# A change to a kernel

A Trainium2 kernel in Tile. Each change is traced through the code before it is run; then its result is given, and at the end why.

## The inputs

From the reference program:

~~~python
D_MODEL = 1024
BATCH = 1
SEQ = 256
DEPTH = 2
DEEPNORM_ALPHA = (2 * DEPTH) ** 0.25
DEEPNORM_BETA = (8 * DEPTH) ** -0.25
LN_EPS = 1e-5
ROPE_THETA = 500000.0
ROPE_FRACTION = 4
RWKV_HEAD_DIM = 64
RWKV_DIM = D_MODEL // 2
RWKV_HEADS = RWKV_DIM // RWKV_HEAD_DIM
DECAY_LORA = max(32, int(round(1.8 * D_MODEL ** 0.5 / 32)) * 32)
ICLR_LORA = max(32, int(round(1.8 * D_MODEL ** 0.5 / 32)) * 32)
GATE_LORA = max(32, int(round(0.6 * D_MODEL ** 0.8 / 32)) * 32)
RWKV_GN_EPS = 64e-5
RWKV_PROJ_COLS = 3 * RWKV_DIM + DECAY_LORA + ICLR_LORA + GATE_LORA
MOBA_HEAD_DIM = 128
MOBA_WIDTH = D_MODEL - RWKV_DIM
MOBA_HEADS = MOBA_WIDTH // MOBA_HEAD_DIM
MOBA_BLOCK = 256
MOBA_TOPK = 3
MOBA_Q_CHUNK = 16
AB_IN_COLS = RWKV_PROJ_COLS + 3 * MOBA_WIDTH
AB_OUT_COLS = RWKV_DIM + MOBA_WIDTH
DIL_PAIRS = ((128, 1), (512, 4), (2048, 16))
DIL_GROUPS = len(DIL_PAIRS)
DIL_HEAD_DIM = 128
DIL_HEADS = D_MODEL // DIL_HEAD_DIM
C_WIDTH = DIL_HEADS * DIL_HEAD_DIM
def setup_inputs(seed: int = 0) -> dict:
    key = jax.random.key(seed)
    ks = iter(jax.random.split(key, 24))
    f32 = jnp.float32
    nrm = lambda shape, scale: jax.random.normal(next(ks), shape, f32) * scale
    D = D_MODEL
    NE = (DEPTH + 1) // 2
    NO = DEPTH // 2
    x = nrm((BATCH, SEQ, D), 1.0)
    ab_w_in = nrm((NE, D, AB_IN_COLS), D ** -0.5)
    ab_shift_mix = jax.random.uniform(next(ks), (NE, RWKV_PROJ_COLS), f32)
    ab_w0 = jax.random.uniform(next(ks), (NE, RWKV_DIM), f32, minval=-6.0, maxval=0.0)
    ab_w_up = nrm((NE, DECAY_LORA, RWKV_DIM), 0.5 * DECAY_LORA ** -0.5)
    ab_a0 = nrm((NE, RWKV_DIM), 0.1)
    ab_a_up = nrm((NE, ICLR_LORA, RWKV_DIM), 0.5 * ICLR_LORA ** -0.5)
    ab_g_up = nrm((NE, GATE_LORA, RWKV_DIM), GATE_LORA ** -0.5)
    ab_k_k = 0.85 + nrm((NE, RWKV_DIM), 0.02)
    ab_k_a = 1.0 + nrm((NE, RWKV_DIM), 0.02)
    ab_r_k = nrm((NE, RWKV_HEADS, RWKV_HEAD_DIM), 0.1)
    ab_lnx_g = 1.0 + nrm((NE, RWKV_DIM), 0.02)
    ab_lnx_b = nrm((NE, RWKV_DIM), 0.02)
    ab_w_out = nrm((NE, AB_OUT_COLS, D), DEEPNORM_BETA * AB_OUT_COLS ** -0.5)
    c_w_in = nrm((NO, D, C_IN_COLS), D ** -0.5)
    c_w_out = nrm((NO, C_WIDTH, D), DEEPNORM_BETA * C_WIDTH ** -0.5)
    ln1_g = 1.0 + nrm((DEPTH, D), 0.02)
    ln1_b = nrm((DEPTH, D), 0.02)
    mlp_w1 = nrm((DEPTH, D, MLP_HIDDEN), D ** -0.5)
    mlp_w2 = nrm((DEPTH, MLP_HIDDEN, D), DEEPNORM_BETA * MLP_HIDDEN ** -0.5)
    ln2_g = 1.0 + nrm((DEPTH, D), 0.02)
    ln2_b = nrm((DEPTH, D), 0.02)
    return {'x': x, 'ab_w_in': ab_w_in, 'ab_shift_mix': ab_shift_mix, 'ab_w0': ab_w0,
            'ab_w_up': ab_w_up, 'ab_a0': ab_a0, 'ab_a_up': ab_a_up, 'ab_g_up': ab_g_up,
            'ab_k_k': ab_k_k, 'ab_k_a': ab_k_a, 'ab_r_k': ab_r_k, 'ab_lnx_g': ab_lnx_g,
            'ab_lnx_b': ab_lnx_b, 'ab_w_out': ab_w_out, 'c_w_in': c_w_in, 'c_w_out': c_w_out,
            'ln1_g': ln1_g, 'ln1_b': ln1_b, 'mlp_w1': mlp_w1, 'mlp_w2': mlp_w2,
            'ln2_g': ln2_g, 'ln2_b': ln2_b}
def setup_inputs(seed=0):
    import zlib
    import numpy as np
    out = dict(_drawn_inputs(seed))
    spreads = {}
    factors = {'ab_w_up': 8.0,
     'ab_a0': 8.0,
     'ab_k_k': 64.0,
     'ab_k_a': 24.372,
     'ab_lnx_g': 27.475,
     'ab_lnx_b': 28.25}
    for name, (base, spread) in spreads.items():
        noise = np.random.default_rng([zlib.crc32(name.encode()), seed]).standard_normal(out[name].shape)
        drawn = base * np.exp(spread * noise) if base else spread * noise
        out[name] = __import__('jax').numpy.asarray(drawn.astype(out[name].dtype))
    for name, factor in factors.items():
        out[name] = (out[name] * factor).astype(out[name].dtype)
    return out
~~~

## The kernel

This version passes the check below. Parts that the changes do not touch are left out, as marked.

~~~python
import math
from contextlib import ExitStack
import numpy as np
import concourse.bass as bass
import concourse.tile as tile
from concourse import mybir
from concourse._compat import with_exitstack
from concourse.masks import make_identity
F32 = mybir.dt.float32
F32R = mybir.dt.float32r
U8 = mybir.dt.uint8
AF = mybir.ActivationFunctionType
ALU = mybir.AluOpType
AX = mybir.AxisListType
PSUM = bass.MemoryType.PSUM
P = 128
T = 256
D = 1024
KT = D // P
DEPTH = 2
ALPHA = (2 * DEPTH) ** 0.25
LN_EPS = 1e-5
GN_EPS = 64e-5
CW = 0.5 * math.exp(-0.5)
# ... lines 25 to 27 left out
SCALE = P ** -0.5
NEG = -1e30
RH = 8
MH = 4
DH = 8
NCHUNK = 211
NW1, NW2, NR, NR2 = 4, 4, 3, 3
NS4, NS2 = 11, 6
RIGHT = "right"
HS = 8 * (16 * P + 16)
NZ = 15
PC_MIX, PC_W0, PC_A0, PC_KK, PC_KA, PC_RK, PC_LG, PC_LB = 0, 15, 19, 23, 27, 31, 35, 39
NPAR = 43
class Stream:
    def __init__(self, nc, src, raws):
        self.nc, self.src, self.raws = nc, src, raws
        self.loaded, self.done, self.pos, self.rpos = 0, 0, 0, 0
        self.pairs, self.raw, self.hl = [], {}, {}
        self.on_pool, self.on_dve = set(), set()
    def add_pairs(self, pool, n):
        new = [(pool.tile([P, D], F32R, name=f"hi{len(self.pairs) + i}"), pool.tile([P, D], F32R, name=f"lo{len(self.pairs) + i}"))
               for i in range(n)]
        self.pairs = new + self.pairs[self.pos:] + self.pairs[:self.pos]
        self.pos = 0
    def add_raws(self, pool, n):
        k = len(self.raws)
        new = [pool.tile([P, D], F32, name=f"raw{k + i}") for i in range(n)]
        self.raws = new + self.raws[self.rpos:] + self.raws[:self.rpos]
        self.rpos = 0
    def load(self, upto):
        while self.loaded < min(upto, NCHUNK):
            i = self.loaded
            self.raw[i] = self.raws[self.rpos]
            self.rpos = (self.rpos + 1) % len(self.raws)
            self.nc.sync.dma_start(out=self.raw[i], in_=self.src[i])
            self.loaded += 1
    def split(self, i, hi, lo, cols):
        r = self.raw[i]
        if i in self.on_dve:
            self.nc.vector.tensor_copy(hi[:, cols], r[:, cols])
        else:
            self.nc.scalar.copy(hi[:, cols], r[:, cols])
        eng = self.nc.gpsimd if i in self.on_pool else self.nc.vector
        eng.tensor_tensor(lo[:, cols], r[:, cols], hi[:, cols].bitcast(F32), ALU.subtract)
    def place(self, i):
        self.hl[i] = self.pairs[self.pos]
        self.pos = (self.pos + 1) % len(self.pairs)
        return self.hl[i]
    def ahead(self, upto):
        while self.done <= min(upto, NCHUNK - 1):
            i = self.done
            self.load(i + 1)
            self.split(i, *self.place(i), slice(0, D))
            self.done += 1
            self.load(self.done + len(self.raws))
    def get(self, i, look):
        self.ahead(max(i, look))
        return self.hl[i]
@with_exitstack
def trunk(ctx: ExitStack, tc: tile.TileContext, w_all, x_nat, x_t, par_in, lora_in, gup2_in, ln_in,
          ropec_in, ropes_in, cmask_in, dmask_in, pmask_in, m16_in, bones_in, id16_in, bm16_in, bm2_in, out):
    nc = tc.nc
    MUL, ADD, SUB, MAX = ALU.mult, ALU.add, ALU.subtract, ALU.max
    pass
    const = ctx.enter_context(tc.tile_pool(name="const", bufs=1))
    psum = ctx.enter_context(tc.tile_pool(name="psum", bufs=1, space=PSUM))
    dram = ctx.enter_context(tc.tile_pool(name="scr", bufs=1, space=bass.MemoryType.DRAM))
    st = Stream(nc, w_all, [const.tile([P, D], F32, name=f"raw{i}") for i in range(NR)])
    st.add_pairs(const, NW1)
    cur = {"i": 0, "look": 1, "np": NW1}
    def nxt():
        i = cur["i"]
        cur["i"] += 1
        return st.get(i, i + cur["look"])
    banks = [psum.tile([P, 512], F32, name=f"bank{i}") for i in range(8)]
    free = list(banks)
    def bank(hold=False):
        b = free.pop(0)
        if not hold:
            free.append(b)
        return b
    def give(bs):
        free.extend(bs)
    def half(hf):
        return slice(hf * 512, hf * 512 + 512)
    def tok_s(tok):
        return slice(tok * P, tok * P + P)
    def v4(ap):
        return ap.rearrange("p (j t) -> p j t", j=4)
    def v8(ap):
        return ap.rearrange("p (j t) -> p j t", j=8)
    def c2(ap):
        return ap.rearrange("p (c t) -> p c t", c=2)
    xh = const.tile([P, KT, T], F32R, name="xh")
    xl = const.tile([P, KT, T], F32R, name="xl")
    par = const.tile([P, NPAR], F32, name="par")
# ... lines 124 to 126 left out
    ypool = tc.tile_pool(name="ypool", bufs=1, side=RIGHT)
    yp = ypool.__enter__()
    pha = tc.tile_pool(name="pha", bufs=1, reuse_waits="tile")
    pa = pha.__enter__()
    xst = [pa.tile([P, D], F32, tag="s4", name="xst", bufs=NS4).rearrange("p (q k t) -> p q k t", q=2, k=2) for _ in range(2)]
    xst = [xst[q // 2][:, q % 2] for q in range(4)]
    def x_part(q):
        ks = slice(2 * q, 2 * q + 2)
        nc.scalar.copy(xh[:, ks, :], xst[q])
        nc.vector.tensor_tensor(xl[:, ks, :], xst[q], xh[:, ks, :].bitcast(F32), SUB)
    warm = const.tile([P, 1], F32, name="warm")
    nc.vector.memset(warm, 0.0)
    nc.scalar.activation(warm, warm, AF.Exp)
    cold = pa.tile([P, T], F32, tag="t1", name="cold", bufs=4)
# ... lines 141 to 159 left out
    def wstat(ps, hl, parts=((0, KT),)):
        hi, lo = hl
        n = 0
        for k0, k1 in parts:
            for w, acts in ((hi, (xh, xl)), (lo, (xh,))):
                for k in range(k0, k1):
                    for a in acts:
                        nc.tensor.matmul(ps, w[:, k * P:(k + 1) * P], a[:, k, :], start=n == 0, stop=n == 3 * KT - 1)
                        n += 1
    def xstat(acc, ah, al, hl, cols, first, last):
        hi, lo = hl
        nc.tensor.matmul(acc, ah, hi[:, cols], start=first, stop=False)
        nc.tensor.matmul(acc, al, hi[:, cols], start=False, stop=False)
        nc.tensor.matmul(acc, ah, lo[:, cols], start=False, stop=last)
    ident = const.tile([P, P], F32, name="ident")
    make_identity(nc, ident)
    mhalf = const.tile([P, 1], F32, name="mhalf")
    nc.gpsimd.memset(mhalf, -0.5)
    def split_evac(ps, dh, dl):
        nc.scalar.copy(dh, ps)
        nc.vector.tensor_tensor(dl, ps, dh.bitcast(F32), SUB)
    def bload(pool, i, nm):
        t = pool.tile([P, D], F32, tag=nm, name=f"{nm}{i}")
        nc.sync.dma_start(out=t, in_=ln_in[i:i + 1, :].partition_broadcast(P))
        return t
    class LN:
        def __init__(self, pool, x, tok, accs, g, b, last):
            self.pool, self.x, self.tok, self.accs, self.g, self.b, self.last = pool, x, tok, accs, g, b, last
            self.u = pool.tile([P, D], F32, tag="u", name="u", bufs=2)
            self.st = pool.tile([P, 2, 6], F32, tag="st", name="st", bufs=2)
        def stats(self, hf):
            c = half(hf)
            with tc.high_priority():
                nc.vector.scalar_tensor_tensor(self.u[:, c], self.x[:, self.tok, c], ALPHA, self.accs[hf], MUL, ADD)
                nc.vector.bn_stats(self.st[:, hf, :], self.u[:, c])
        def norm(self):
            with tc.high_priority():
                self._norm()
        def _norm(self):
            mv = self.pool.tile([P, 2], F32, tag="mv", name="mv", bufs=2)
            rs = self.pool.tile([P, 1], F32, tag="rs", name="rs", bufs=2)
            nc.vector.bn_aggr(mv, self.st)
            nc.vector.tensor_scalar_add(rs, mv[:, 1:2], LN_EPS)
            nc.gpsimd.tensor_tensor(rs, rs, mhalf, ALU.pow)
            for hf in range(2):
                c = half(hf)
                nc.vector.scalar_tensor_tensor(self.u[:, c], self.u[:, c], mv[:, 0:1], self.g[:, c], SUB, MUL)
                nc.vector.scalar_tensor_tensor(self.x[:, self.tok, c], self.u[:, c], rs, self.b[:, c], MUL, ADD)
                if self.last:
                    nc.sync.dma_start(out=out[self.tok, :, c], in_=self.x[:, self.tok, c])
        def trans(self, hf):
            tp = bank()
            for j in range(4):
                k = hf * 4 + j
                nc.tensor.transpose(tp[:, j * P:(j + 1) * P], self.x[:, self.tok, k * P:(k + 1) * P], ident)
            ks, ts = slice(hf * 4, hf * 4 + 4), tok_s(self.tok)
            with tc.high_priority():
                split_evac(v4(tp), xh[:, ks, ts], xl[:, ks, ts])
    def tail(lnpool, x, accs, g, b, last, use, n0, ks, after, mid=None):
        n = len(ks)
        lns = [LN(lnpool, x, tok, accs[tok], g, b, last) for tok in range(2)]
        def mm(tok, j, hf):
            ah, al = use(ks[j], tok)
            xstat(accs[tok][hf], ah, al, st.hl[n0 + j], half(hf), False, j == n - 1)
# ... lines 224 to 260 left out
    def mlp(pool, lnpool, x, li, last, after):
        hs = {}
        def hpair(grp, pr):
            if (grp, pr) not in hs:
                hs[grp, pr] = (pool().tile([P, 512], F32R, tag="hh", name="hh", bufs=8),
                               pool().tile([P, 512], F32R, tag="hl", name="hl", bufs=8))
            return hs[grp, pr]
        def use(k, tok):
            h_h, h_l = hs[k // 8, k % 8 // 2]
            o = (k % 2) * T + tok * P
            return h_h[:, o:o + P], h_l[:, o:o + P]
        def up_tok(tok, outs):
            for hf in range(2):
                r = pool().tile([P, 512], F32, tag="r", name="r", bufs=2)
                s = pool().tile([P, 512], F32, tag="s", name="st", bufs=4)
                nc.scalar.activation(r, outs[tok][hf], AF.Relu)
                nc.vector.tensor_tensor(s, r, r, MUL)
                yield hf, s
        def up_trans(tok, hf, s):
            tp = bank()
            for j in range(4):
                nc.tensor.transpose(tp[:, j * P:(j + 1) * P], s[:, j * P:(j + 1) * P], ident)
            for p2 in range(2):
                h_h, h_l = hpair(0, hf * 2 + p2)
                d = [t.rearrange("p (q t) -> p q t", q=2)[:, :, tok_s(tok)] for t in (h_h, h_l)]
                split_evac(tp[:, p2 * T:p2 * T + T].rearrange("p (q t) -> p q t", q=2), *d)
        def first(ln):
            outs = [[bank(True) for _ in range(2)] for _ in range(2)]
            pend = []
            def done(tok):
                pend.extend((tok, hf, s) for hf, s in up_tok(tok, outs))
            by_token(outs, ln, done)
            for o in outs:
                give(o)
            return pend
        def rest(pend):
            def up(grp, pr):
                ps = bank()
                for q in range(2):
                    wstat(ps[:, q * T:(q + 1) * T], nxt())
                r = pool().tile([P, 512], F32, tag="r", name="r", bufs=2)
                s = pool().tile([P, 512], F32, tag="s", name="s", bufs=4)
                h_h, h_l = hpair(grp, pr)
                nc.scalar.activation(r, ps, AF.Relu)
                nc.scalar.activation(h_h, r, AF.Square)
                nc.vector.tensor_tensor(s, r, r, MUL)
                nc.vector.tensor_tensor(h_l, s, h_h.bitcast(F32), SUB)
            accs = [[bank(True) for hf in range(2)] for t in range(2)]
            def down(grp):
                for j in range(8):
                    hl = nxt()
                    for tok in range(2):
                        ah, al = use(grp * 8 + j, tok)
                        for hf in range(2):
                            xstat(accs[tok][hf], ah, al, hl, half(hf), grp == 0 and j == 0, False)
# ... lines 316 to 331 left out
    yh = [const.tile([P, 4, T], F32R, name=f"yh{i}") for i in range(2)]
    yl = [const.tile([P, 4, T], F32R, name=f"yl{i}") for i in range(2)]
    lora = pa.tile([P, 2, 512], F32, name="lora")
    nc.sync.dma_start(out=lora, in_=lora_in)
    bones = pa.tile([P, P], F32, name="bones")
    nc.sync.dma_start(out=bones, in_=bones_in)
    pmf = pa.tile([P, 4, P], F32, tag="s2", name="pmf", bufs=NS2)
    pmask = pa.tile([P, 4, P], U8, name="pmask")
    gup2 = pa.tile([P, 512], F32, name="gup2")
    m16 = pa.tile([P, P], F32, name="m16")
    bm16 = pa.tile([P, 8, 16], F32, name="bm16")
    bm2 = pa.tile([P, 2, 16], F32, name="bm2")
    X64s = [pa.tile([64, 8, 64], F32, name=f"X{c}") for c in range(2)]
    gT = pa.tile([P, 2, 16, 16], F32, name="gT")
    gI, gX = gT[:, 0], gT[:, 1]
    ropec = const.tile([32, 2, T], F32, name="ropec")
    ropes = const.tile([32, 2, T], F32, name="ropes")
    cmask = pa.tile([P, 384], F32, name="cmask")
    def consts():
        for t, src in ((pmf, pmask_in), (gI, id16_in), (gup2, gup2_in), (bm16, bm16_in), (bm2, bm2_in), (m16, m16_in),
                       (ropec, ropec_in), (ropes, ropes_in), (cmask, cmask_in)):
            nc.sync.dma_start(out=t, in_=src)
    cneg = const.tile([P, 1], F32, name="cneg")
    nc.gpsimd.memset(cneg, -CW)
    cpos = const.tile([P, 1], F32, name="cpos")
    nc.gpsimd.memset(cpos, CW)
    mkt = pa.tile([P, 8, 3, P], F32, name="mkt")
    om = const.tile([P, NZ], F32, name="om")
    nc.vector.tensor_scalar(om, par[:, PC_MIX:PC_MIX + NZ], -1.0, 1.0, MUL, ADD)
    hwa = const.tile([P, 8], F32, name="hwa")
    nc.vector.tensor_scalar_mul(hwa, par[:, PC_W0:PC_W0 + 8], 0.5)
    hka = const.tile([P, 4], F32, name="hka")
    nc.vector.tensor_scalar_mul(hka, par[:, PC_KA:PC_KA + 4], 0.5)
    oka = const.tile([P, 4], F32, name="oka")
    nc.vector.tensor_scalar(oka, hka, -1.0, 1.0, MUL, ADD)
    hkk = const.tile([P, 4], F32, name="hkk")
    nc.vector.tensor_scalar_mul(hkk, par[:, PC_KK:PC_KK + 4], 0.5)
    def pcol(c, i):
        return par[:, c + i:c + i + 1]
    def mixed(dst, ps, mt):
        nc.scalar.activation(dst, ps, AF.Copy, scale=om[:, mt:mt + 1])
        nc.vector.scalar_tensor_tensor(dst[:, 1:T], ps[:, 0:T - 1], pcol(PC_MIX, mt), dst[:, 1:T], MUL, ADD)
    def s4(name, dt=F32):
        return pa.tile([P, 1024], dt, tag="s4", name=name, bufs=NS4)
    def s2(name):
        return pa.tile([P, 512], F32, tag="s2", name=name, bufs=NS2)
    def t1(name):
        return pa.tile([P, T], F32, tag="t1", name=name, bufs=4)
    def rows(h):
        return slice((h % 2) * 64, (h % 2) * 64 + 64)
    def hs(h):
        return slice(h * 64, h * 64 + 64)
    def fs(f):
        return slice(f * P, f * P + P)
    def proj(mt, dst, parts=((0, KT),)):
        ps = bank()[:, 0:T]
        wstat(ps, nxt(), parts)
        mixed(dst, ps, mt)
    Pm, Pi, ath = v4(s4("Pm")), v4(s4("Pi")), v4(s4("ath"))
    zk, n2 = v4(s4("zk")), v4(s4("n2"))
    AR_ = [s4(f"AR{i}").rearrange("p (f c a t) -> p f c a t", f=2, c=2, a=2) for i in range(2)]
    Bt = s4("Bt").rearrange("p (f c t) -> p f c t", f=4, c=2)
    Kt = s4("Kt").rearrange("p (f c t) -> p f c t", f=4, c=2)
    km = v4(s4("km"))
    def AR(ft):
        return AR_[ft // 2][:, ft % 2]
    zwa = t1("zwa")
    wps, aps = [], []
    def lora_mm():
        wps.extend(bank(True) for i in range(2))
        aps.extend(bank(True) for i in range(2))
        for ft in range(4):
            for i, pp in enumerate((wps, aps)):
                r = slice(64 * i, 64 * i + 64)
                nc.tensor.matmul(pp[ft // 2][:, (ft % 2) * T:(ft % 2) * T + T], lora[r, 0, fs(ft)], zwa[r, :],
                                 start=True, stop=True)
    def decay(ft):
        cs = slice((ft % 2) * T, (ft % 2) * T + T)
        wth, dec, inv = t1("wth"), t1("dec"), t1("inv")
        nc.scalar.activation(wth, wps[ft // 2][:, cs], AF.Tanh, bias=hwa[:, ft:ft + 1], scale=0.5)
        nc.scalar.activation(dec, wth, AF.Exp, bias=cneg, scale=-CW)
        nc.scalar.activation(inv, wth, AF.Exp, bias=cpos, scale=CW)
        nc.scalar.activation(ath[:, ft, :], aps[ft // 2][:, cs], AF.Tanh, bias=hwa[:, 4 + ft:5 + ft], scale=0.5)
        for c in range(2):
            ts = tok_s(c)
            nc.vector.tensor_tensor_scan(Pm[:, ft, ts], dec[:, ts], dec[:, ts], E_C0, MUL, ALU.bypass)
            nc.vector.tensor_tensor_scan(Pi[:, ft, ts], inv[:, ts], inv[:, ts], E_MC0, MUL, ALU.bypass)
        nc.vector.tensor_tensor(wth, Pm[:, ft, :], Pi[:, ft, :], MUL)
        nc.vector.scalar_tensor_tensor(Pi[:, ft, :], wth, 2.0, Pi[:, ft, :], SUB, MUL)
    def ksq(ft):
        nc.scalar.activation(n2[:, ft, :], zk[:, ft, :], AF.Square, scale=pcol(PC_KK, ft))
    def knorm(pr):
        psn = bank()
        for q in range(2):
            nc.tensor.matmul(psn[:, q * T:(q + 1) * T], bones, n2[:, 2 * pr + q, :], start=True, stop=True)
        nc.vector.tensor_scalar_max(n2[:, 2 * pr:2 * pr + 2, :], psn.rearrange("p (q t) -> p q t", q=2), 1e-24)
    def knorm_end():
        nc.scalar.activation(n2, n2, AF.Ln)
        nc.scalar.activation(n2, n2, AF.Exp, scale=-0.5)
    def pre(ft):
        fac = t1("fac")
        nc.scalar.activation(fac, ath[:, ft, :], AF.Identity, bias=oka[:, ft:ft + 1], scale=hka[:, ft:ft + 1])
        nc.vector.scalar_tensor_tensor(Pi2(ft), ath[:, ft, :], 1.0, Pi[:, ft, :], ADD, MUL)
        nc.vector.tensor_tensor(km[:, ft, :], zk[:, ft, :], fac, MUL)
        nc.vector.tensor_tensor(Kt[:, ft], c2(km[:, ft, :]), c2(Pi[:, ft, :]), MUL)
    def Pi2(ft):
        return ath[:, ft, :]
    def post(ft):
        nc.vector.scalar_tensor_tensor(n2[:, ft, :], zk[:, ft, :], hkk[:, ft:ft + 1], n2[:, ft, :], MUL, MUL)
        kc, pc = c2(n2[:, ft, :]), c2(Pm[:, ft, :])
        nc.vector.tensor_tensor(Bt[:, ft], kc, c2(Pi2(ft)), MUL)
        nc.vector.scalar_tensor_tensor(AR(ft)[:, :, 0, 1:P], kc[:, :, 1:P], 2.0, pc[:, :, 0:P - 1], MUL, MUL)
        nc.vector.tensor_scalar_mul(AR(ft)[:, :, 0, 0:1], kc[:, :, 0:1], 2.0 * E_C0)
    def v_tok(pr):
        psv = bank()
        for c in range(2):
            for q in range(2):
                nc.tensor.transpose(psv[:, c * T + q * P:c * T + q * P + P], zv[:, 2 * pr + q, tok_s(c)], ident)
        nc.scalar.copy(vN[:, :, pr * T:(pr + 1) * T], c2(psv))
    abT = {}
    dA = dram.tile([16 * HS], F32, name="dA")
    dT = dram.tile([2, P * 256], F32, name="dT")
    def ab_mm(c):
        pss = [bank(), bank()]
        for j in range(4):
            for e in range(2):
                h = 2 * j + e
                nc.tensor.matmul(pss[e][:, fs(j)], Bt[rows(h), j, c, :], AR(j)[rows(h), c, 0, :], start=True, stop=True)
        for e in range(2):
            nc.vector.copy_predicated(abT[c][:, e * 4:e * 4 + 4, :], pmask[:, 3:4, :].to_broadcast([P, 4, P]), v4(pss[e]))
        dst = bass.AP(tensor=dA.tensor, offset=dA.offset + c * 8 * HS, ap=[[P, P], [HS, 8], [1, P]])
        nc.scalar.dma_start(out=dst, in_=abT[c])
    gA = pa.tile([P, 16, 16], F32, name="gA")
    gtmp = pa.tile([P, 256], F32, name="gtmp")
    def g_load():
        nc.sync.dma_start(out=gA, in_=bass.AP(tensor=dA.tensor, offset=dA.offset, ap=[[16 * P + 16, P], [P, 16], [1, 16]]))
    pend = pa.tile([P, 4, 1], F32, name="pend")
    def r_step(ft):
        nc.vector.scalar_tensor_tensor(AR(ft)[:, :, 1, :], c2(zr[:, ft, :]), -1.0, c2(Pm[:, ft, :]), MUL, MUL)
        nc.vector.scalar_tensor_tensor(km[:, ft, :], zr[:, ft, :], pcol(PC_RK, ft), km[:, ft, :], MUL, MUL)
    G2 = v4(yp.tile([P, 1024], F32, name="G2"))
    gate = v4(yp.tile([P, 1024], F32, name="gate"))
    def bonus(pr):
        psb = bank()
        for q in range(2):
            nc.tensor.matmul(psb[:, q * T:(q + 1) * T], bones, km[:, 2 * pr + q, :], start=True, stop=True)
        s = slice(2 * pr, 2 * pr + 2)
        nc.vector.tensor_tensor(G2[:, s, :], psb.rearrange("p (q t) -> p q t", q=2), zv[:, s, :], MUL)
    def mk_step(c, heads):
        for h in heads:
            ps = bank()
            nc.tensor.matmul(ps[:, 0:P], Bt[rows(h), h // 2, c, :], AR(h // 2)[rows(h), c, 1, :], start=True, stop=True)
            nc.tensor.matmul(ps[:, P:3 * P], Kt[rows(h), h // 2, c, :],
                             AR(h // 2)[rows(h), c].rearrange("p a t -> p (a t)"), start=True, stop=True)
            nc.vector.copy_predicated(mkt[:, h], pmask[:, 0:3, :], ps[:, 0:3 * P].rearrange("p (a t) -> p a t", a=3))
    def g_steps(j0, j1):
        for j in range(j0, j1):
            n, m = 15 - j, j + 1
            tmp = gtmp[:, 0:n * m].rearrange("p (a b) -> p a b", a=n)
            nc.vector.tensor_tensor(tmp, gA[:, j, j + 1:16].unsqueeze(2).to_broadcast([P, n, m]),
                                    gI[:, j:j + 1, 0:m].to_broadcast([P, n, m]), MUL)
            nc.vector.tensor_tensor(gI[:, j + 1:16, 0:m], gI[:, j + 1:16, 0:m], tmp, ADD)
    cT = pa.tile([P, 2, 16, 16], F32, name="cT")
    def g_back():
        nc.vector.tensor_copy(gX, gI.rearrange("p a b -> p b a"))
        for i in range(2):
            nc.sync.dma_start(out=dT[i].rearrange("(p n) -> p n", p=P), in_=gT[:, i].rearrange("p a b -> p (a b)"))
        for i in range(2):
            nc.sync.dma_start(out=cT[:, i], in_=bass.AP(tensor=dT.tensor, offset=dT.offset + i * P * 256,
                                                        ap=[[16, P], [2048, 16], [1, 16]]))
    zg = {}
    def sig(q):
        nc.scalar.activation(zg[q], zg[q], AF.Tanh, scale=0.5)
        nc.vector.tensor_scalar(zg[q], zg[q], 0.5, 0.5, MUL, ADD)
    def gate_step(pr):
        ps = bank()
        for q in range(2):
            o = ps[:, q * T:(q + 1) * T]
            nc.tensor.matmul(o, lora[:, 1, fs(2 * pr + q)], zg[0], start=True, stop=False)
            nc.tensor.matmul(o, gup2[:, fs(2 * pr + q)], zg[1], start=False, stop=True)
        s = slice(2 * pr, 2 * pr + 2)
        nc.scalar.copy(gate[:, s, :], ps.rearrange("p (q t) -> p q t", q=2))
        for ft in (2 * pr, 2 * pr + 1):
            nc.vector.scalar_tensor_tensor(G2[:, ft, :], G2[:, ft, :], pcol(PC_LB, ft), gate[:, ft, :], ADD, MUL)
    BK = []
    def bk_step(src):
        ps = bank()
        for ft in range(4):
            nc.tensor.transpose(ps[:, fs(ft)], src[:, ft, 0, :], ident)
        d = s2("bk")
        nc.scalar.copy(d, ps)
        BK.append(d)
    accv = []
    def mv_chunk(ch):
        if ch == 0:
            accv.extend(bank(True) for t in range(2))
        hl = nxt()
        for kk in range(2):
            k = ch * 2 + kk
            for tok in range(2):
                xstat(accv[tok], xh[:, k, tok_s(tok)], xl[:, k, tok_s(tok)], hl, half(kk), k == 0, k == KT - 1)
    def mv_end():
        for tok in range(2):
            nc.scalar.copy(vb[:, tok, :], accv[tok])
        give(accv)
    Tc, TT, Wc, X64 = {}, {}, {}, {}
    odd = [(slice(b, b + 32), slice(b + 32, b + 64)) for b in (0, 64)]
    a16s = {}
    def t_expand(c):
        Tc[c] = pa.tile([P, 8, 32], F32, tag="Tc", name="Tc", bufs=2)
        TT[c] = v8(s4(f"TT{c}"))
        nc.vector.tensor_tensor(Tc[c].rearrange("p h (u s) -> p h u s", u=2),
                                cT[:, 0, c * 8:c * 8 + 8, :].unsqueeze(2).to_broadcast([P, 8, 2, 16]),
                                bm2.unsqueeze(1).to_broadcast([P, 8, 2, 16]), MUL)
        nc.gpsimd.tensor_tensor(TT[c].rearrange("p h (b s) -> p h b s", b=8),
                                cT[:, 1, c * 8:c * 8 + 8, :].unsqueeze(2).to_broadcast([P, 8, 8, 16]),
                                bm16.unsqueeze(1).to_broadcast([P, 8, 8, 16]), MUL)
    def a16_step(c):
        for i in range(2):
            a = pa.tile([P, 4, P], F32, tag="a16", name="a16", bufs=2)
            nc.gpsimd.tensor_tensor(a, abT[c][:, 4 * i:4 * i + 4, :], m16.unsqueeze(1).to_broadcast([P, 4, P]), MUL)
            a16s[c, i] = a
    def w16(c):
        psW = bank()[:, 0:P].rearrange("p (h s) -> p h s", h=8)
        for h in range(8):
            nc.tensor.matmul(psW[:, h, :], a16s[c, h // 4][:, h % 4, :], Tc[c][:, h, 0:16], start=True, stop=True)
        Wc[c] = pa.tile([P, 8, 64], F32, tag="W", name="W", bufs=2)
        nc.scalar.copy(Wc[c][:, :, 0:16], psW)
    def t16(c):
        psT = bank()[:, 0:P].rearrange("p (h s) -> p h s", h=8)
        for h in range(8):
            nc.tensor.matmul(psT[:, h, :], TT[c][:, h, :], Wc[c][:, h, 0:16], start=True, stop=True)
        nc.vector.tensor_tensor(Tc[c][:, :, 0:16], Tc[c][:, :, 0:16], psT, ADD)
        for b in range(0, P, 32):
            nc.vector.transpose(TT[c][b:b + 32, :, b:b + 32], Tc[c][b:b + 32])
    def w32(c):
        psW = bank()[:, 0:T].rearrange("p (h s) -> p h s", h=8)
        for h in range(8):
            for lo_, hi_ in odd:
                nc.tensor.matmul(psW[hi_, h, :], abT[c][lo_, h, hi_], Tc[c][lo_, h, :], start=True, stop=True)
        for lo_, hi_ in odd:
            nc.scalar.copy(Wc[c][hi_, :, 0:32], psW[hi_])
        X = X64[c] = X64s[c]
        nc.gpsimd.tensor_copy(X[0:32, :, 0:32], Tc[c][0:32])
        nc.gpsimd.tensor_copy(X[32:64, :, 32:64], Tc[c][32:64])
    def t32(c):
        psT = bank()[:, 0:T].rearrange("p (h s) -> p h s", h=8)
        for h in range(8):
            for lo_, hi_ in odd:
                nc.tensor.matmul(psT[lo_, h, :], Wc[c][hi_, h, 0:32], TT[c][hi_, h, hi_], start=True, stop=True)
        for lo_, hi_ in odd:
            nc.vector.tensor_copy(TT[c][lo_, :, hi_], psT[lo_])
        nc.vector.transpose(X64[c][32:64, :, 0:32], TT[c][0:32, :, 32:64])
    def w64(c):
        psW = v8(bank())
        for h in range(8):
            nc.tensor.matmul(psW[64:128, h, :], abT[c][0:64, h, 64:128], X64[c][:, h, :], start=True, stop=True)
        nc.scalar.copy(Wc[c][64:128], psW[64:128])
    def t64(c):
        psT = v8(bank())
        for h in range(8):
            nc.tensor.matmul(psT[0:64, h, :], Wc[c][64:128, h, :], TT[c][64:128, h, 64:128], start=True, stop=True)
        nc.vector.tensor_copy(TT[c][0:64, :, 64:128], psT[0:64])
    RU = {}
    def r_mm(c):
        psR = bank()
        for h in range(8):
            if c == 1 and h % 2 == 0:
                nc.tensor.matmul(psR[:, fs(h // 2)], AR(h // 2)[:, 1, 0, :], S0[:, h // 2, :], start=True, stop=False)
            nc.tensor.matmul(psR[:, hs(h)], mkt[:, h, 1, :], vN[:, c, hs(h)], start=c == 0, stop=c == 0 or h % 2 == 1)
        RU["R", c] = s2(f"R{c}")
        nc.scalar.copy(RU["R", c], psR)
    def u_mm(c):
        R = RU["R", c]
        psU = bank()
        for h in range(8):
            nc.tensor.matmul(psU[:, hs(h)], TT[c][:, (h % 2) * 4 + h // 2, :], R[:, hs(h)], start=True, stop=True)
        RU["U", c] = s2(f"U{c}")
        nc.scalar.copy(RU["U", c], psU)
    def s_mm():
        U = RU["U", 0]
        psS = bank()
        for ft in range(4):
            nc.tensor.matmul(psS[:, fs(ft)], BK[0][:, fs(ft)], U[:, fs(ft)], start=True, stop=False)
            nc.tensor.matmul(psS[:, fs(ft)], BK[1][:, fs(ft)], vN[:, 0, fs(ft)], start=False, stop=True)
        for e in range(2):
            r = slice(64 * e, 64 * e + 64)
            nc.vector.tensor_tensor(S0[r, :, r], v4(psS)[r, :, r], pend[r].to_broadcast([64, 4, 64]), MUL)
    ys = {}
    def y_mm(c):
        U = RU["U", c]
        psY = bank()
        for h in range(8):
            if c == 1 and h % 2 == 0:
                nc.tensor.matmul(psY[:, fs(h // 2)], AR(h // 2)[:, 1, 1, :], S0[:, h // 2, :], start=True, stop=False)
            nc.tensor.matmul(psY[:, hs(h)], mkt[:, h, 2, :], vN[:, c, hs(h)], start=c == 0, stop=False)
            nc.tensor.matmul(psY[:, hs(h)], mkt[:, h, 0, :], U[:, hs(h)], start=False, stop=c == 0 or h % 2 == 1)
        y8 = v8(psY)
        mu = yp.tile([P, 8, 1], F32, tag="mu", name="mu", bufs=2)
        va = yp.tile([P, 8, 1], F32, tag="va", name="va", bufs=2)
        yc = yp.tile([P, 512], F32, tag="yc", name="yc", bufs=2)
        ysq = yp.tile([P, 512], F32, tag="ysq", name="ysq", bufs=2)
        ys[c] = yc, ysq
        nc.vector.tensor_reduce(mu, y8, AX.X, ADD)
        nc.vector.tensor_scalar_mul(mu, mu, -1.0 / 64.0)
        nc.vector.tensor_tensor(v8(yc), y8, mu.to_broadcast([P, 8, 64]), ADD)
        nc.scalar.activation(ysq, yc, AF.Square)
        nc.vector.tensor_reduce(va, v8(ysq), AX.X, ADD)
        nc.vector.tensor_scalar_add(va, va, 64.0 * GN_EPS)
        nc.gpsimd.tensor_tensor(va, va, mhalf.unsqueeze(1).to_broadcast([P, 8, 1]), ALU.pow)
        nc.vector.scalar_tensor_tensor(v8(yc), v8(yc), 8.0, va.to_broadcast([P, 8, 64]), MUL, MUL)
    def y_out(c):
        yc, ysq = ys[c]
        psT = bank()
        for ft in range(4):
            nc.tensor.transpose(psT[:, fs(ft)], yc[:, fs(ft)], ident)
        ts = tok_s(c)
        yst = v4(ysq)
        for ft in range(4):
            nc.vector.scalar_tensor_tensor(yst[:, ft, :], psT[:, fs(ft)], pcol(PC_LG, ft), gate[:, ft, ts], MUL, MUL)
        nc.vector.tensor_tensor(yst, yst, G2[:, :, ts], ADD)
        nc.scalar.copy(yh[1][:, :, ts], yst)
        nc.vector.tensor_tensor(yl[1][:, :, ts], yst, yh[1][:, :, ts].bitcast(F32), SUB)
    def rope(pool, qk, bufs):
        sw = pool.tile([32, 512], F32, tag="sw", name="sw", bufs=bufs)
        nc.vector.stream_shuffle(sw, qk[0:32, :], [(i + 16) % 32 for i in range(32)])
        rc, rs_ = ropec.rearrange("p a t -> p (a t)"), ropes.rearrange("p a t -> p (a t)")
        nc.gpsimd.tensor_tensor(qk[0:32, :], qk[0:32, :], rc, MUL)
        nc.vector.tensor_tensor(sw, sw, rs_, MUL)
        nc.gpsimd.tensor_tensor(qk[0:32, :], qk[0:32, :], sw, ADD)
    def addmax(o, a, m, mx):
        nc.vector.tensor_tensor_reduce(out=o, in0=a, in1=m, scale=1.0, scalar=-3.0e38, op0=ADD, op1=MAX, accum_out=mx)
    mo = {}
    def m_proj(h, q):
        if q == 0:
            mo[h] = bank(True)
        ps = mo[h]
        wstat(ps[:, q * T:(q + 1) * T], nxt())
        if q == 1:
            qk = s2("qk")
            nc.scalar.copy(qk, ps)
            give([ps])
            rope(pa, qk, 1)
            mo[h] = qk
    def m_scores(h):
        qk = mo[h]
        pS = bank()
        nc.tensor.matmul(pS[:, 0:P], qk[:, 0:P], qk[:, T:T + P], start=True, stop=True)
        nc.tensor.matmul(pS[:, P:3 * P], qk[:, P:T], qk[:, T:2 * T], start=True, stop=True)
        e = pa.tile([P, 384], F32, tag="e", name="e", bufs=2)
        mx = pa.tile([P, 2], F32, tag="mx", name="mx", bufs=2)
        sm = pa.tile([P, 2], F32, tag="sm", name="sm", bufs=2)
        rg = (slice(0, P), slice(P, 3 * P))
        for i in range(2):
            addmax(e[:, rg[i]], pS[:, rg[i]], cmask[:, rg[i]], mx[:, i:i + 1])
        nc.vector.tensor_scalar_mul(mx, mx, -SCALE)
        for i in range(2):
            nc.scalar.activation(e[:, rg[i]], e[:, rg[i]], AF.Exp, bias=mx[:, i:i + 1], scale=SCALE, accum_out=sm[:, i:i + 1])
        nc.vector.reciprocal(sm, sm)
        for i in range(2):
            nc.gpsimd.tensor_scalar_mul(e[:, rg[i]], e[:, rg[i]], sm[:, i:i + 1])
        mo[h] = e
    def m_trans(h):
        e = mo[h]
        pT = bank()
        for j in range(3):
            nc.tensor.transpose(pT[:, fs(j)], e[:, fs(j)], ident)
        mo[h] = pa.tile([P, 384], F32, tag="eT", name="eT", bufs=1)
        nc.scalar.copy(mo[h], pT[:, 0:384])
    def m_out(h):
        eT = mo[h]
        pO = bank()
        nc.tensor.matmul(pO[:, 0:P], vb[:, 0, fs(h)], eT[:, 0:P], start=True, stop=True)
        nc.tensor.matmul(pO[:, P:T], vb[:, 0, fs(h)], eT[:, P:2 * P], start=True, stop=False)
        nc.tensor.matmul(pO[:, P:T], vb[:, 1, fs(h)], eT[:, 2 * P:3 * P], start=False, stop=True)
        split_evac(pO[:, 0:T], yh[0][:, h, :], yl[0][:, h, :])
    accs = []
    def usey(j, tok):
        return yh[j // 4][:, j % 4, tok_s(tok)], yl[j // 4][:, j % 4, tok_s(tok)]
    def out_chunk(j):
        if j == 0:
            accs[:] = [[bank(True) for hf in range(2)] for t in range(2)]
        hl = nxt()
        for tok in range(2):
            ah, al = usey(j, tok)
            for hf in range(2):
                xstat(accs[tok][hf], ah, al, hl, half(hf), j == 0, False)
    proj(0, zwa, [(k, k + 2) for k in range(0, KT, 2)])
    nc.scalar.activation(zwa[0:64, :], zwa[0:64, :], AF.Tanh)
    cur["look"] = 2
    nc.gpsimd.memset(mkt, 0.0)
    for c in range(2):
        nc.gpsimd.memset(X64s[c][0:32, :, 32:64], 0.0)
    proj(1, zk[:, 0, :])
    ksq(0)
    lora_mm()
    consts()
    for ft in range(1, 4):
        proj(1 + ft, zk[:, ft, :])
        ksq(ft)
        decay(ft - 1)
        if ft == 3:
            knorm(0)
    nc.vector.tensor_copy(pmask, pmf)
    zv = v4(s4("zv"))
    proj(9, zv[:, 0, :])
    decay(3)
    give(wps)
    give(aps)
    knorm(1)
    st.ahead(cur["i"] + 2)
    knorm_end()
    pre(0)
    proj(10, zv[:, 1, :])
    pre(1)
    pre(2)
    proj(11, zv[:, 2, :])
    pre(3)
    post(0)
    post(1)
    vN = s4("vN").rearrange("p (c v) -> p c v", c=2)
    proj(12, zv[:, 3, :])
    post(2)
    post(3)
    for c in range(2):
        abT[c] = v8(s4(f"abT{c}"))
        nc.gpsimd.memset(abT[c], 0.0)
    zr = v4(s4("zr"))
    proj(5, zr[:, 0, :])
    v_tok(0)
    ab_mm(0)
    ab_mm(1)
    g_load()
    r_step(0)
    proj(6, zr[:, 1, :])
    v_tok(1)
    r_step(1)
    proj(7, zr[:, 2, :])
    r_step(2)
    g_steps(0, 4)
    proj(8, zr[:, 3, :])
    r_step(3)
    nc.vector.tensor_scalar_mul(pend, Pm[:, :, P - 1:P], E_MC0)
    g_steps(4, 15)
    g_back()
    zg[0] = t1("zg0")
    proj(13, zg[0])
    sig(0)
    bonus(0)
    zg[1] = t1("zg1")
    proj(14, zg[1])
    sig(1)
    mk_step(0, range(0, 4))
    a16_step(0)
    mv_chunk(0)
    bonus(1)
    gate_step(0)
    t_expand(0)
    mv_chunk(1)
    mk_step(0, range(4, 8))
    a16_step(1)
    mv_chunk(2)
    w16(0)
    gate_step(1)
    t_expand(1)
    vb = s4("vb").rearrange("p (c v) -> p c v", c=2)
    S0 = v4(s2("S0"))
    nc.gpsimd.memset(S0, 0.0)
    mv_chunk(3)
    mv_end()
    t16(0)
    w16(1)
    bk_step(Bt)
    bk_step(Kt)
    m_proj(0, 0)
    w32(0)
    t16(1)
    r_mm(0)
    m_proj(0, 1)
    t32(0)
    w32(1)
    m_proj(1, 0)
    w64(0)
    t32(1)
    m_scores(0)
    m_proj(1, 1)
    t64(0)
    w64(1)
    m_trans(0)
    m_proj(2, 0)
    u_mm(0)
    t64(1)
    m_out(0)
    m_scores(1)
    m_proj(2, 1)
    s_mm()
    y_mm(0)
    mk_step(1, range(0, 4))
    m_trans(1)
    m_proj(3, 0)
    mk_step(1, range(4, 8))
    r_mm(1)
    y_out(0)
    m_out(1)
    m_scores(2)
    m_proj(3, 1)
    u_mm(1)
    m_trans(2)
    out_chunk(0)
    y_mm(1)
    m_scores(3)
    m_out(2)
    out_chunk(1)
    y_out(1)
    out_chunk(2)
    m_trans(3)
    m_out(3)
    pha.__exit__(None, None, None)
    wts2 = ctx.enter_context(tc.tile_pool(name="wts2", bufs=1, reuse_waits="tile"))
    st.add_pairs(wts2, NW2)
    st.add_raws(wts2, NR2)
    cur["np"] = NW1 + NW2
    cur["look"] = NW1 + NW2 - 2
    lnp = ctx.enter_context(tc.tile_pool(name="lnp", bufs=1, reuse_waits="tile"))
    x = lnp.tile([P, 2, D], F32, name="x")
    nc.sync.dma_start(out=x, in_=x_nat)
    g = bload(lnp, 0, "g")
    b = bload(lnp, 1, "b")
    vpool = tc.tile_pool(name="vpool", bufs=1, reuse_waits="tile")
    vp = vpool.__enter__()
    vd = vp.tile([P, 2, D], F32, name="vd")
    def v_half(hf, between):
        n0 = cur["i"]
        acc = [bank(True) for _ in range(2)]
        for tok in range(2):
# ... lines 867 to 875 left out
    def v_first(ln):
        v_half(0, lambda k: ln.trans(k - 6) if k >= 6 else None)
    pools = {}
    def mid0():
        ypool.__exit__(None, None, None)
        pools["cm"] = tc.tile_pool(name="phm", bufs=1, reuse_waits="tile")
        pools["m"] = pools["cm"].__enter__()
    tail(lnp, x, accs, g, b, False, usey, cur["i"], (4, 5, 6, 7, 3), mlp(lambda: pools["m"], lnp, x, 1, False, v_first), mid0)
    pools["cm"].__exit__(None, None, None)
    phd = tc.tile_pool(name="phd", bufs=1, reuse_waits="tile")
    pd = phd.__enter__()
    dmask = pd.tile([P, 1152], F32, name="dmask")
# ... lines 888 to 891 left out
    def d_chunk(h, c):
        if c % 2 == 0:
            dq["ps"] = bank()
        ps = dq["ps"]
        wstat(ps[:, (c % 2) * T:(c % 2) * T + T], nxt())
        if c % 2 == 1:
            t = pd.tile([P, 512], F32, tag="qk", name="qk", bufs=4)
            nc.scalar.copy(t, ps)
            rope(pd, t, 2)
            dq.setdefault(h, []).extend([t[:, 0:T], t[:, T:2 * T]])
    def d_scores(h):
        kT, *qs = dq.pop(h)
        e = pd.tile([P, 1152], F32, tag="e", name="e", bufs=2)
        mx = pd.tile([P, 4], F32, tag="mx", name="mx", bufs=2)
        sm = pd.tile([P, 3], F32, tag="sm", name="sm", bufs=2)
# ... lines 907 to 918 left out
        pp = pd.tile([P, 384], F32, tag="pp", name="pp", bufs=2)
        for i, (o, n, d) in enumerate(((0, P, 0), (384, T, P))):
            dd = pp[:, d:d + n]
            nc.gpsimd.tensor_tensor(dd, e[:, o:o + n], e[:, o + n:o + 2 * n], ADD)
            nc.gpsimd.tensor_tensor(dd, dd, e[:, o + 2 * n:o + 3 * n], ADD)
            nc.gpsimd.tensor_scalar_mul(dd, dd, sm[:, i:i + 1])
        de[h] = pp
    def d_trans(h):
        pp = de.pop(h)
        pT = bank()
        for j in range(3):
            nc.tensor.transpose(pT[:, fs(j)], pp[:, fs(j)], ident)
        dt[h] = pd.tile([P, 384], F32, tag="eT", name="eT", bufs=5)
        nc.scalar.copy(dt[h], pT[:, 0:384])
    def d_out(h):
        eT = dt.pop(h)
        pO = bank()
        nc.tensor.matmul(pO[:, 0:P], vd[:, 0, fs(h)], eT[:, 0:P], start=True, stop=True)
        nc.tensor.matmul(pO[:, P:T], vd[:, 0, fs(h)], eT[:, P:2 * P], start=True, stop=False)
        nc.tensor.matmul(pO[:, P:T], vd[:, 1, fs(h)], eT[:, 2 * P:3 * P], start=False, stop=True)
        split_evac(pO[:, 0:T], yh[h // 4][:, h % 4, :], yl[h // 4][:, h % 4, :])
    for h in range(DH):
        d_chunk(h, 0)
        d_chunk(h, 1)
        if h >= 2:
            d_trans(h - 2)
        d_chunk(h, 2)
        if h >= 1:
            d_scores(h - 1)
        if 0 <= h - 2 < 4:
            d_out(h - 2)
        d_chunk(h, 3)
    def between(k):
        if k == 3:
            d_trans(6)
    v_half(1, between)
    d_scores(7)
    d_out(4)
    d_out(5)
    out_chunk(0)
    d_out(6)
    out_chunk(1)
    d_trans(7)
    out_chunk(2)
    d_out(7)
    phd.__exit__(None, None, None)
    vpool.__exit__(None, None, None)
    phm = tc.tile_pool(name="phm2", bufs=1, reuse_waits="tile")
    pm = phm.__enter__()
    tail(lnp, x, accs, g, b, False, usey, cur["i"], range(3, 8), mlp(lambda: pm, lnp, x, 3, True, None))
    phm.__exit__(None, None, None)
    assert cur["i"] == NCHUNK, (cur["i"], NCHUNK)
def _colblocks(w, starts):
    outs = []
    for s in starts:
        e = min(s + P, w.shape[1])
        blk = w[:, s:e]
        if e - s < P:
            blk = np.concatenate([blk, np.zeros((w.shape[0], P - (e - s)), w.dtype)], axis=1)
        outs.append(blk.reshape(KT, P, P).transpose(1, 0, 2).reshape(P, D))
    return outs
def _layout(inp):
    f = np.float32
    ab = np.asarray(inp["ab_w_in"])[0]
    cw = np.asarray(inp["c_w_in"])[0]
    ch = []
    o_wd, o_gd, o_m = 1536, 1664, 1824
    rk = ab[:, :o_m]
    ch += _colblocks(rk, [o_wd])
    ch += _colblocks(rk, [512 + P * i for i in range(4)])
    ch += _colblocks(rk, [1024 + P * i for i in range(4)])
    ch += _colblocks(rk, [P * i for i in range(4)])
    ch += _colblocks(rk, [o_gd, o_gd + P])
    vm = ab[:, o_m + 1024:o_m + 1536].reshape(4, 2, P, 512)
    ch += [vm[i].transpose(1, 0, 2).reshape(P, D) for i in range(4)]
    for h in range(MH):
        ch += _colblocks(ab, [o_m + P * h, o_m + 512 + P * h])
    wo = np.asarray(inp["ab_w_out"])[0].reshape(KT, P, D)
    ch += [wo[k] for k in (4, 5, 6, 0, 1, 2, 3, 7)]
    def mlp_chunks(li):
        w1 = np.asarray(inp["mlp_w1"])[li]
        w2 = np.asarray(inp["mlp_w2"])[li].reshape(32, P, D)
        r = [w1[k * P:(k + 1) * P, 0:D] for k in range(KT)]
        r += _colblocks(w1, [m * P for m in range(8, 16)])
        r += [w2[k] for k in range(16)]
        for grp in (2, 3):
            r += _colblocks(w1, [(grp * 8 + j) * P for j in range(8)])
            r += [w2[grp * 8 + j] for j in range(8)]
        return r
    def v_chunks(hf):
        v = cw[:, 4096 + 512 * hf:4608 + 512 * hf].reshape(4, 2, P, 512)
        return [v[i].transpose(1, 0, 2).reshape(P, D) for i in range(4)]
    ch += mlp_chunks(0)
    ch += v_chunks(0)
    for h in range(DH):
        ch += _colblocks(cw, [3072 + h * P] + [g * D + h * P for g in range(3)])
    ch += v_chunks(1)
    co = np.asarray(inp["c_w_out"])[0].reshape(KT, P, D)
    ch += [co[k] for k in range(KT)]
    ch += mlp_chunks(1)
    w_all = np.stack(ch)
    x = np.asarray(inp["x"])[0]
    x_nat = np.ascontiguousarray(x.reshape(2, P, D).transpose(1, 0, 2))
    x_t = np.ascontiguousarray(x.T.reshape(KT, P, T).transpose(1, 0, 2))
    def cols(v):
        v = np.asarray(v).reshape(-1)
        pad = (-v.size) % P
        return np.concatenate([v, np.zeros(pad, f)]).reshape(-1, P).T
    mix = np.asarray(inp["ab_shift_mix"])[0]
    par = np.concatenate([
        cols(mix[o_wd:o_gd]), cols(mix[512:1024]), cols(mix[0:512]), cols(mix[1024:1536]), cols(mix[o_gd:o_m]),
        cols(inp["ab_w0"]), cols(inp["ab_a0"]), cols(inp["ab_k_k"]), cols(inp["ab_k_a"]),
        cols(inp["ab_r_k"]), cols(inp["ab_lnx_g"]), cols(inp["ab_lnx_b"])], axis=1)
    gup = np.asarray(inp["ab_g_up"])[0]
    lora = np.stack([np.concatenate([np.asarray(inp["ab_w_up"])[0], np.asarray(inp["ab_a_up"])[0]], axis=0),
                     gup[:P]], axis=1)
    ln = np.stack([np.asarray(inp[k])[li] for li in range(DEPTH) for k in ("ln1_g", "ln1_b", "ln2_g", "ln2_b")])
    arr = {"w_all": w_all, "x_nat": x_nat, "x_t": x_t, "par": par, "lora": lora, "gup2": np.concatenate([gup[P:], np.zeros((2 * P - gup.shape[0], 512), f)]), "ln": ln}
    return arr
def _constants():
    f = np.float32
    half = 16
    inv = (f(500000.0) ** (-np.arange(half, dtype=f) / f(half))).astype(f)
    ang = np.arange(T, dtype=f)[None, :] * inv[:, None]
    cos, sin = np.cos(ang).astype(f), np.sin(ang).astype(f)
    ropec = np.concatenate([cos, cos], axis=0)
    ropes = np.concatenate([-sin, sin], axis=0)
    ropec = np.stack([ropec, ropec], axis=1)
# ... lines 1047 to 1049 left out
    def add(ok):
        return np.where(ok, f(0), f(NEG)).astype(f)
# ... lines 1052 to 1066 left out
_ORDER = ["w_all", "x_nat", "x_t", "par", "lora", "gup2", "ln", "ropec", "ropes", "cmask", "dmask", "pmask", "m16",
          "bones", "id16", "bm16", "bm2"]
def kernel(**inputs):
# ... lines 1070 to 1074 left out
    for name in _ORDER:
        a = np.ascontiguousarray(arrs[name])
        arrays[f"in_{name}_dram"] = a
        args.append(nc.dram_tensor(f"in_{name}_dram", a.shape, mybir.dt.from_np(a.dtype), kind="ExternalInput").ap())
    out = nc.dram_tensor("out_0_dram", (2, P, D), F32, kind="ExternalOutput").ap()
    with tile.TileContext(nc) as tc:
        trunk(tc, *args, out)
    r = _run(nc, [arrays], core_ids=[0])
    return r.results[0]["out_0_dram"].reshape(1, T, D)
~~~

## The check

Each version is built for the chip and then run in the instruction-level simulator with its race detector on. The run must end, and the outputs must be finite and agree with the reference within bounds. A version can fail by a data race, a semaphore race, a deadlock, NaN or inf, wrong values, a read of memory that it has not written, or a refusal by the build. The simulator fills memory that was never written with NaN and refuses most reads of bytes that still belong to an earlier tile. Tile gives a tile its slot at its first write; tiles of one tag take their slots in the order in which the code first writes them, while other ready work may be reordered; a deadlock over slots is found when the kernel is built.

## Change 1, to the kernel above

~~~diff
--- before.py
+++ after.py
@@ -756,60 +756,60 @@
     for c in range(2):
         abT[c] = v8(s4(f"abT{c}"))
         nc.gpsimd.memset(abT[c], 0.0)
-    zr = v4(s4("zr"))
-    proj(5, zr[:, 0, :])
+    mv_chunk(0)
     v_tok(0)
     ab_mm(0)
     ab_mm(1)
     g_load()
+    mv_chunk(1)
+    v_tok(1)
+    zr = v4(s4("zr"))
+    mv_chunk(2)
+    a16_step(0)
+    mv_chunk(3)
+    g_steps(0, 8)
+    vb = s4("vb").rearrange("p (c v) -> p c v", c=2)
+    mv_end()
+    proj(5, zr[:, 0, :])
     r_step(0)
+    g_steps(8, 15)
+    g_back()
     proj(6, zr[:, 1, :])
-    v_tok(1)
     r_step(1)
     proj(7, zr[:, 2, :])
     r_step(2)
-    g_steps(0, 4)
+    t_expand(0)
     proj(8, zr[:, 3, :])
     r_step(3)
     nc.vector.tensor_scalar_mul(pend, Pm[:, :, P - 1:P], E_MC0)
-    g_steps(4, 15)
-    g_back()
+    a16_step(1)
+    mk_step(0, range(0, 4))
     zg[0] = t1("zg0")
+    w16(0)
     proj(13, zg[0])
     sig(0)
+    t_expand(1)
     bonus(0)
     zg[1] = t1("zg1")
+    t16(0)
     proj(14, zg[1])
     sig(1)
-    mk_step(0, range(0, 4))
-    a16_step(0)
-    mv_chunk(0)
-    bonus(1)
-    gate_step(0)
-    t_expand(0)
-    mv_chunk(1)
+    w16(1)
     mk_step(0, range(4, 8))
-    a16_step(1)
-    mv_chunk(2)
-    w16(0)
-    gate_step(1)
-    t_expand(1)
-    vb = s4("vb").rearrange("p (c v) -> p c v", c=2)
     S0 = v4(s2("S0"))
     nc.gpsimd.memset(S0, 0.0)
-    mv_chunk(3)
-    mv_end()
-    t16(0)
-    w16(1)
+    m_proj(0, 0)
+    bonus(1)
+    w32(0)
+    t16(1)
+    gate_step(0)
     bk_step(Bt)
     bk_step(Kt)
-    m_proj(0, 0)
-    w32(0)
-    t16(1)
-    r_mm(0)
     m_proj(0, 1)
     t32(0)
+    r_mm(0)
     w32(1)
+    gate_step(1)
     m_proj(1, 0)
     w64(0)
     t32(1)
@@ -987,10 +987,10 @@
     ch += _colblocks(rk, [o_wd])
     ch += _colblocks(rk, [512 + P * i for i in range(4)])
     ch += _colblocks(rk, [1024 + P * i for i in range(4)])
+    vm = ab[:, o_m + 1024:o_m + 1536].reshape(4, 2, P, 512)
+    ch += [vm[i].transpose(1, 0, 2).reshape(P, D) for i in range(4)]
     ch += _colblocks(rk, [P * i for i in range(4)])
     ch += _colblocks(rk, [o_gd, o_gd + P])
-    vm = ab[:, o_m + 1024:o_m + 1536].reshape(4, 2, P, 512)
-    ch += [vm[i].transpose(1, 0, 2).reshape(P, D) for i in range(4)]
     for h in range(MH):
         ch += _colblocks(ab, [o_m + P * h, o_m + 512 + P * h])
     wo = np.asarray(inp["ab_w_out"])[0].reshape(KT, P, D)
~~~

### Trace

1. Hunks in order.
- Hunk 1a: `mv_chunk(0..3)` and `mv_end` move ahead of `proj(5..8)`. This touches the stream order, the held banks `accv`, and the first writes of `vb` and `zr` (tag `s4`, `NS4 = 11`).
- Hunk 1b: `g_steps` is split 0–8 and 8–15. `g_back`, `a16_step`, `t_expand`, `w16` and `t16` move. This touches `gA`, `gI`, `cT`, tags `a16`, `Tc`, `W`, and `TT` in `s4`.
- Hunk 1c: `bonus(1)`, `gate_step`, `bk_step` and `r_mm(0)` move among the `m_proj` calls. This touches `zv`, `km`, tags `s2` and `t1`, and the bank rotation.
- Hunk 2: in `_layout` the four `vm` chunks move before the r and gate chunks.

2. Do the chunks match the `nxt()` calls? The new layout is 0 `o_wd`, 1–4 k, 5–8 v, 9–12 `vm`, 13–16 r, 17–18 gate, then the head chunks. The calls are `proj(0)`, `proj(1..4)`, `proj(9..12)`, `mv_chunk(0..3)`, `proj(5..8)`, `proj(13)`, `proj(14)`, `m_proj(0, 0)`. Each call gets its chunk, and the count stays 211.

3. Is each moved read preceded by its writer? `g_steps(0, 8)` follows `g_load()`, and j = 0..14 is covered once. `t_expand(0)` follows `g_back()`. `a16_step(c)` follows `ab_mm(c)`. `mk_step(0, range(0, 4))` follows `r_step(3)`. `gate_step(0)` follows both `sig` calls and `bonus(0)`, and `gate_step(1)` follows `bonus(1)`. `vb` is bound before `mv_end()`. Every read has its writer earlier in the code.

4. Tag `a16` has `bufs=2`. `a16_step(1)` needs both slots of `a16_step(0)`, whose last reader is `w16(0)`. `w16(0)` reads `a16s[0, ·]` and `Tc[0]`, nothing from `a16_step(1)`, so this tag alone forms no cycle.

5. Slots of `s4` before the changed code. Lines 141–159 are left out; the two `xst` tiles are counted as released after `x_part`, and any tile still held there would only raise the count.
- Through `post(1)` the first writes are `zk`, `n2`, `ath`, `Pm`, `Pi`, `zv`, `km`, `Kt`, `Bt`, `AR0`.
- `Pi` ends at `pre(3)`, and `AR1` starts at `post(2)`.
- `zk`, `n2` and `ath` end at `post(3)`.
- Live are then `Pm`, `zv`, `km`, `Kt`, `Bt`, `AR0`, `AR1`, which makes 7. The two `abT` memsets make 9.

6. Check of the count against the passing order: `zr` 10, `vN` 11. Then `Pm` ends at `pend`, and `zv` and `km` end at `bonus(1)`, giving 8. `TT0`, `TT1` and `vb` bring it back to 11. The peak equals `NS4 = 11`, so the count agrees with the constant.

7. New order. `v_tok(0)` writes `vN`: 10. `mv_end()` runs `nc.scalar.copy(vb[:, tok, :], accv[tok])`: 11. `zr = v4(s4("zr"))` stands earlier in the text, but the slot comes at the first write, the `mixed` activation of `proj(5, zr[:, 0, :])`, which follows `mv_end()`. `zr` is the twelfth tile. Can any of the eleven end without `zr`?

8. The holders one by one.
- `Pm`, `km`, `AR0`, `AR1`: `r_step(ft)` accesses them in instructions that read `zr[:, ft, :]`.
- `zv`: `bonus` multiplies `zv` by `psb`, which is formed from the `km` that `r_step` rewrites.
- `Bt`, `Kt`: `mk_step` pairs them with `AR(h // 2)[rows(h), c, 1, :]`, written by `r_step`.
- `vN`: `r_mm` and `y_mm` read it together with `mkt` from `mk_step`.
- `abT0`, `abT1`: the last reader is `w64(c)`, which reads `X64[c]`. `t32` fills that from `TT[c]`, an `s4` tile first written after `zr` in the code order.
- `vb` remains; its readers are `m_out(0..3)`.

9. Can `m_out` run before `zr` has a slot? After `give(accv)` all 8 banks rotate. Name them A to H from `proj(5)` on.
- First round: `proj(5)` A, `proj(6)` B, `proj(7)` C, `proj(8)` D, `mk_step` heads 0–3 E to H.
- Second round: `w16(0)` A, `proj(13)` B, `bonus(0)` C, `t16(0)` D, `proj(14)` E, `w16(1)` F, heads 4–7 G, H, A, B.
- `m_proj(0, 0)` then takes C through `bank(True)`.

Its matmuls overwrite C, so they depend on the earlier readers of C, among them `mixed(zr[:, 2, :], ...)` of `proj(7)`. The chain `m_proj(0)`, `m_scores(0)`, `m_trans(0)`, `m_out(0)` therefore lies behind a write to `zr`, and `vb` cannot be released.

10. All eleven holders depend on `zr`, and `zr` needs one of their slots. Reordering ready work cannot break this, because each edge is a data dependency, a bank dependency or the first-write order of the tag.

11. Remaining places. `t1` holds only `zg0` and `zg1` of 4 slots once `pre(3)` is done. In `s2`, `S0`, two `bk`, `qk` and `R0` make 5 of 6 after `pmf` has ended. No operand, engine or shape is new, and pool sizes are unchanged.

12. Weighing. The stream order and the moved reads are sound. The `s4` cycle of steps 7–10 holds on every schedule, and a deadlock over slots is found at the build, before any run could show another fault. The forecast is a deadlock at the first write of `zr` in `proj(5)`.

Verdict before the run: it deadlocks (chance of passing: 4 in 100).

### Result

The version deadlocked.

~~~text
DeadlockException: Deadlock detected!
Tile a16_842 (needed by I-843, InstTensorTensor from kernel.py::552) is waiting for a slot of tag 'a16' (without tag= or offset=, a tile's tag is its name) of pool 'pha' (bufs=2); all of that tag's slots are held by a16_656, a16_658.
Tile zr_640 (needed by I-721, InstActivation from kernel.py::372) is waiting for a slot of tag 's4' of pool 'pha' (bufs=11); all of that tag's slots are held by AR0_171, AR1_172, Bt_173, Kt_174, Pm_166, abT0_573, abT1_575, km_175, vN_535, vb_691, zv_401.
If the tiles on a line above must be live at the same time, raise bufs= for their tag or give some of them another tag.
  line 1080, in kernel: with tile.TileContext(nc) as tc:
~~~

## Trying a fix

Step 7 found it. On the message's s4 line, `zr_640` lacks a slot because `vb_691` joined ten tiles awaiting `r_step` or its dependents. The a16 line (`a16_842`; `a16_656`, `a16_658`) is likely its bank consequence. The early `mv_end()` is moved behind `pend`; the early chunks stay.

~~~diff
--- before.py
+++ after.py
@@ -769,6 +769,4 @@
     mv_chunk(3)
     g_steps(0, 8)
-    vb = s4("vb").rearrange("p (c v) -> p c v", c=2)
-    mv_end()
     proj(5, zr[:, 0, :])
     r_step(0)
@@ -783,4 +781,6 @@
     r_step(3)
     nc.vector.tensor_scalar_mul(pend, Pm[:, :, P - 1:P], E_MC0)
+    vb = s4("vb").rearrange("p (c v) -> p c v", c=2)
+    mv_end()
     a16_step(1)
     mk_step(0, range(0, 4))
~~~

`zr` becomes the eleventh s4 tile. `Pm` and `zr` end at `pend` and `r_step(3)`, giving slots to `TT0` and `vb`; `TT1` waits for `bonus(1)` to release `zv` or `km`, and nothing before `bonus(1)` reads `TT1`. Two banks stay held through `proj(8)`, leaving six. The a16 wait clears with `w16(0)`. The main risk is a second slot wait around `TT1` or an unseen fault in the moved steps. Chance of passing: 84 in 100.

The patched version passed the check.

The pass confirms that the build no longer stops over `s4` and that the early chunks keep their results correct; it was not run on a chip. The patch cures the fault. It gives up the early evacuation: two banks stay held through `proj(8)`, leaving six to rotate. `t_expand(0)` still stands before `proj(8)`, so `TT0` waits for `r_step(3)`. The bank explanation of the `a16` line was not tested alone.

## Why change 1 failed

By the check's rules, a tile takes its slot at its first write, and tiles of one tag do so in code order. A full tag therefore needs one holder whose last use does not depend on the next tile. Before the change, `zr` was written before `vb`, and `r_step(3)` had ended `zr`, the `pend` line `Pm`, and `bonus(1)` `zv` and `km` by then. The cycle lies in the kernel's own dependencies.

On a chip. The build stops while the instructions are being ordered, so no program exists and nothing reaches a chip.

The trace in hindsight. Steps 7 to 10 decided it, and they hold. Step 6 is false in its recount: it forgot that `zr` too ends, at `r_step(3)`, so the count falls to 7 and not 8, and `TT0`, `TT1` and `vb` bring it to 10 and not 11. The peak of 11 stands all the same, reached when `zr` and `vN` are both live, and the forecast does not rest on the slip. Step 5 assumed that the left-out lines leave no further `s4` tile live and that `xst` had been released; the message's list settles that. The bank rotation in step 9 rested on the left-out lines leaving no bank held. Step 4 closed tag `a16` as no cycle alone; the patched version leaves both `a16_step` calls in place and passes.

To carry over. When a reordering moves a first write earlier or a last use later within a tag, so that its peak may pass `bufs`, recount the live tiles at each first write, not at the `tile()` call. For the tile over the limit, check whether any holder can reach its last read without it, including through PSUM bank reuse.
